# Layer norm: the first token tile's upper half is scaled on ScalarE and shifted on GpSimd, with ScalarE's output-projection heads and table preload moved

A Trainium2 kernel in raw Bass, reviewed for correctness before it was run.

## The reference

~~~python
import math
import jax, jax.numpy as jnp
from jax import lax
import numpy as np
D_MODEL = 1024
BATCH = 1
SEQ = 256
DEPTH = 2
ATTN_HEADS = 8
HEAD_DIM = 64
ATTN_WIDTH = ATTN_HEADS * HEAD_DIM
CONV_GROUPS = 8
CONV_WIDTH = D_MODEL - ATTN_WIDTH
CONV_KERNEL = 31
MIX_IN = 3 * ATTN_WIDTH + 2 * CONV_WIDTH
ROPE_THETA = 10000.0
MOBA_BLOCK = 256
MOBA_TOPK = 3
MOBA_Q_CHUNK = 32
PEER_HEADS = 8
PEER_NKEYS = 128
PEER_EXPERTS = PEER_NKEYS * PEER_NKEYS
PEER_QDIM = 256
PEER_HALF = PEER_QDIM // 2
PEER_TOPK = 16
PEER_TOK_CHUNK = 128
DEEPNORM_ALPHA = (2 * DEPTH) ** 0.25
DEEPNORM_BETA = (8 * DEPTH) ** -0.25
LN_EPS = 1e-5
kernel_name = "hymba_moba_conformer_peer_deepnorm"
def layer_norm(x, g, b):
    xf = x.astype(jnp.float32)
    mu = jnp.mean(xf, axis=-1, keepdims=True)
    xc = xf - mu
    var = jnp.mean(xc * xc, axis=-1, keepdims=True)
    y = xc * lax.rsqrt(var + LN_EPS) * g.astype(jnp.float32) + b.astype(jnp.float32)
    return y.astype(x.dtype)
def rope_tables(S):
    pos = jnp.arange(S, dtype=jnp.float32)
    inv = jnp.power(ROPE_THETA, -jnp.arange(0, HEAD_DIM, 2, dtype=jnp.float32) / HEAD_DIM)
    ang = pos[:, None] * inv[None, :]
    return jnp.cos(ang), jnp.sin(ang)
def apply_rope(t, cos, sin):
    tf = t.astype(jnp.float32)
    half = HEAD_DIM // 2
    t1, t2 = tf[..., :half], tf[..., half:]
    out = jnp.concatenate([t1 * cos - t2 * sin, t2 * cos + t1 * sin], axis=-1)
    return out.astype(t.dtype)
def split_heads(t, B, S):
    return t.reshape(B, S, ATTN_HEADS, HEAD_DIM).transpose(0, 2, 1, 3)
def moba_attention(q, k, v):
    B, H, S, Dh = q.shape
    nb = -(-S // MOBA_BLOCK)
    sp = nb * MOBA_BLOCK
    pad = ((0, 0), (0, 0), (0, sp - S), (0, 0))
    kb = jnp.pad(k, pad).reshape(B, H, nb, MOBA_BLOCK, Dh)
    vb = jnp.pad(v, pad).reshape(B, H, nb, MOBA_BLOCK, Dh)
    k_mean = jnp.mean(kb.astype(jnp.float32), axis=3)
    gate = jnp.einsum('bhsd,bhnd->bhsn', q.astype(jnp.float32), k_mean)
    q_blk = jnp.arange(S) // MOBA_BLOCK
    fully_past = jnp.arange(nb)[None, :] < q_blk[:, None]
    gate = jnp.where(fully_past, gate, -jnp.inf)
    n_sel = max(1, min(MOBA_TOPK, nb - 1))
    sel_score, sel_idx = lax.top_k(gate, n_sel)
    sel_valid = jnp.isfinite(sel_score)
    nc = S // MOBA_Q_CHUNK
    scale = HEAD_DIM ** -0.5
    b_ix = jnp.arange(B)[:, None, None, None]
    h_ix = jnp.arange(H)[None, :, None, None]
    def to_chunks(a):
        a = a.reshape(B, H, nc, MOBA_Q_CHUNK, *a.shape[3:])
        return jnp.moveaxis(a, 2, 0)
    def chunk_fn(args):
        q_c, idx_c, valid_c, start = args
        k_sel = kb[b_ix, h_ix, idx_c]
        v_sel = vb[b_ix, h_ix, idx_c]
        own = start // MOBA_BLOCK
        k_own = lax.dynamic_index_in_dim(kb, own, axis=2, keepdims=False)
        v_own = lax.dynamic_index_in_dim(vb, own, axis=2, keepdims=False)
        s_sel = jnp.einsum('bhqd,bhqrpd->bhqrp', q_c, k_sel,
                           preferred_element_type=jnp.float32) * scale
        s_sel = jnp.where(valid_c[..., None], s_sel, -jnp.inf)
        s_sel = s_sel.reshape(B, H, MOBA_Q_CHUNK, n_sel * MOBA_BLOCK)
        q_pos = start + jnp.arange(MOBA_Q_CHUNK)
        k_pos = own * MOBA_BLOCK + jnp.arange(MOBA_BLOCK)
        s_own = jnp.einsum('bhqd,bhpd->bhqp', q_c, k_own,
                           preferred_element_type=jnp.float32) * scale
        s_own = jnp.where(k_pos[None, :] <= q_pos[:, None], s_own, -jnp.inf)
        p = jax.nn.softmax(jnp.concatenate([s_sel, s_own], axis=-1), axis=-1).astype(v.dtype)
        p_sel = p[..., :n_sel * MOBA_BLOCK].reshape(B, H, MOBA_Q_CHUNK, n_sel, MOBA_BLOCK)
        p_own = p[..., n_sel * MOBA_BLOCK:]
        return (jnp.einsum('bhqrp,bhqrpd->bhqd', p_sel, v_sel)
                + jnp.einsum('bhqp,bhpd->bhqd', p_own, v_own))
    starts = jnp.arange(nc, dtype=jnp.int32) * MOBA_Q_CHUNK
    out = lax.map(chunk_fn, (to_chunks(q), to_chunks(sel_idx), to_chunks(sel_valid), starts))
    return jnp.moveaxis(out, 0, 2).reshape(B, H, S, Dh)
def conformer_conv(a, gate, w, b, g, beta):
    u = a * jax.nn.sigmoid(gate)
    u = lax.conv_general_dilated(u, w[:, None, :], window_strides=(1,),
                                 padding=[(CONV_KERNEL - 1, 0)],
                                 dimension_numbers=('NWC', 'WIO', 'NWC'),
                                 feature_group_count=CONV_WIDTH) + b
    return jax.nn.silu(layer_norm(u, g, beta))
def peer_ffn(x, w_q, sub_keys, u_tab, v_tab):
    B, S, D = x.shape
    q = (x @ w_q).reshape(B, S, PEER_HEADS, 2, PEER_HALF)
    s = jnp.einsum('bshcd,hckd->bshck', q, sub_keys, preferred_element_type=jnp.float32)
    top_s, top_i = lax.top_k(s, PEER_TOPK)
    comb = top_s[..., 0, :, None] + top_s[..., 1, None, :]
    comb = comb.reshape(B, S, PEER_HEADS, PEER_TOPK * PEER_TOPK)
    best_s, best_c = lax.top_k(comb, PEER_TOPK)
    i1 = jnp.take_along_axis(top_i[..., 0, :], best_c // PEER_TOPK, axis=-1)
    i2 = jnp.take_along_axis(top_i[..., 1, :], best_c % PEER_TOPK, axis=-1)
    expert = (i1 * PEER_NKEYS + i2).reshape(B, S, PEER_HEADS * PEER_TOPK)
    gates = jax.nn.softmax(best_s, axis=-1).reshape(B, S, PEER_HEADS * PEER_TOPK).astype(x.dtype)
    nc = S // PEER_TOK_CHUNK
    def to_chunks(a):
        a = a.reshape(B, nc, PEER_TOK_CHUNK, *a.shape[2:])
        return jnp.moveaxis(a, 1, 0)
    def chunk_fn(args):
        x_c, e_c, g_c = args
        u = u_tab[e_c]
        h = jax.nn.gelu(jnp.einsum('bcd,bced->bce', x_c, u), approximate=False)
        return jnp.einsum('bce,bced->bcd', g_c * h, v_tab[e_c])
    y = lax.map(chunk_fn, (to_chunks(x), to_chunks(expert), to_chunks(gates)))
    return jnp.moveaxis(y, 0, 1).reshape(B, S, D)
def setup_inputs(seed: int = 0) -> dict:
    key = jax.random.key(seed)
    ks = jax.random.split(key, 16)
    f32 = jnp.float32
    x = jax.random.normal(ks[0], (BATCH, SEQ, D_MODEL), f32)
    col_scale = jnp.concatenate([
        jnp.ones((2 * ATTN_WIDTH,), f32),
        jnp.full((ATTN_WIDTH,), DEEPNORM_BETA, f32),
        jnp.ones((2 * CONV_WIDTH,), f32)])
    w_in = jax.random.normal(ks[1], (DEPTH, D_MODEL, MIX_IN), f32) * D_MODEL ** -0.5 * col_scale
    conv_w = jax.random.normal(ks[2], (DEPTH, CONV_KERNEL, CONV_WIDTH), f32) * CONV_KERNEL ** -0.5
    conv_b = 0.01 * jax.random.normal(ks[3], (DEPTH, CONV_WIDTH), f32)
    conv_ln_g = 1.0 + 0.01 * jax.random.normal(ks[4], (DEPTH, CONV_WIDTH), f32)
    conv_ln_b = 0.01 * jax.random.normal(ks[5], (DEPTH, CONV_WIDTH), f32)
    w_out = jax.random.normal(ks[6], (DEPTH, D_MODEL, D_MODEL), f32) * D_MODEL ** -0.5 * DEEPNORM_BETA
    ln1_g = 1.0 + 0.01 * jax.random.normal(ks[7], (DEPTH, D_MODEL), f32)
    ln1_b = 0.01 * jax.random.normal(ks[8], (DEPTH, D_MODEL), f32)
    peer_wq = jax.random.normal(ks[9], (DEPTH, D_MODEL, PEER_HEADS * PEER_QDIM), f32) * D_MODEL ** -0.5
    peer_keys = jax.random.normal(ks[10], (DEPTH, PEER_HEADS, 2, PEER_NKEYS, PEER_HALF), f32) * PEER_HALF ** -0.5
    peer_u = jax.random.normal(ks[11], (DEPTH, PEER_EXPERTS, D_MODEL), f32) * D_MODEL ** -0.5
    peer_v = jax.random.normal(ks[12], (DEPTH, PEER_EXPERTS, D_MODEL), f32) * DEEPNORM_BETA
    ln2_g = 1.0 + 0.01 * jax.random.normal(ks[13], (DEPTH, D_MODEL), f32)
    ln2_b = 0.01 * jax.random.normal(ks[14], (DEPTH, D_MODEL), f32)
    return {"x": x, "w_in": w_in, "conv_w": conv_w, "conv_b": conv_b,
            "conv_ln_g": conv_ln_g, "conv_ln_b": conv_ln_b, "w_out": w_out,
            "ln1_g": ln1_g, "ln1_b": ln1_b, "peer_wq": peer_wq, "peer_keys": peer_keys,
            "peer_u": peer_u, "peer_v": peer_v, "ln2_g": ln2_g, "ln2_b": ln2_b}
def reference(x, w_in, conv_w, conv_b, conv_ln_g, conv_ln_b, w_out, ln1_g, ln1_b,
              peer_wq, peer_keys, peer_u, peer_v, ln2_g, ln2_b):
    B, S, _ = x.shape
    cos, sin = rope_tables(S)
    cuts = [ATTN_WIDTH, 2 * ATTN_WIDTH, 3 * ATTN_WIDTH, 3 * ATTN_WIDTH + CONV_WIDTH]
    for l in range(DEPTH):
        proj = x @ w_in[l]
        q, k, v, a, g = jnp.split(proj, cuts, axis=-1)
        q = apply_rope(split_heads(q, B, S), cos, sin)
        k = apply_rope(split_heads(k, B, S), cos, sin)
        attn = moba_attention(q, k, split_heads(v, B, S))
        attn = attn.transpose(0, 2, 1, 3).reshape(B, S, ATTN_WIDTH)
        conv = conformer_conv(a, g, conv_w[l], conv_b[l], conv_ln_g[l], conv_ln_b[l])
        mixed = jnp.concatenate([attn, conv], axis=-1) @ w_out[l]
        x = layer_norm(DEEPNORM_ALPHA * x + mixed, ln1_g[l], ln1_b[l])
        ffn = peer_ffn(x, peer_wq[l], peer_keys[l], peer_u[l], peer_v[l])
        x = layer_norm(DEEPNORM_ALPHA * x + ffn, ln2_g[l], ln2_b[l])
    return x
_drawn_inputs = setup_inputs
def setup_inputs(seed=0):
    import zlib
    import numpy as np
    out = dict(_drawn_inputs(seed))
    spreads = {}
    factors = {'conv_b': 2.841, 'conv_ln_g': 3.419, 'conv_ln_b': 3.476}
    for name, (base, spread) in spreads.items():
        noise = np.random.default_rng([zlib.crc32(name.encode()), seed]).standard_normal(out[name].shape)
        drawn = base * np.exp(spread * noise) if base else spread * noise
        out[name] = __import__('jax').numpy.asarray(drawn.astype(out[name].dtype))
    for name, factor in factors.items():
        out[name] = (out[name] * factor).astype(out[name].dtype)
    return out
~~~

## The kernel before

This version passed the check below.

Parts that the change does not touch are left out, as marked.

~~~python
from contextlib import ExitStack
import numpy as np
import concourse.bass as bass
from concourse import mybir
P = 128
SEQ, D, DEPTH = 256, 1024, 2
HEADS, DH = 8, 64
AW = HEADS * DH
CW = D - AW
TAPS = 31
PH, NK, TOPK = 8, 128, 16
HC = 2 * PH
ALPHA = (2 * DEPTH) ** 0.25
EPS = 1e-5
SCALE = DH ** -0.5
MASKED = -1e30
LOWEST = -3e38
TT = SEQ // P
KC = D // P
CT = CW // P
PAIRS = HEADS // 2
HALF = D // 2
# ... lines 23 to 28 left out
TILES = V0 + NK
RING = 4
HALF_TILES = U0 + NK - WQ0
UNITS = HALF_TILES // 2
RAW_RING, UNIT_SLOTS, UNIT_SEMS = 8, 8, 4
EARLY = 4
QP_BANKS = 3
BOUND_UNIT = 2.0 ** -26
LEAST = 2.0 ** -100
EXPONENT = 0x7F800000
LN_REACH = float(D) ** 0.5
HI_LEAD, LO_LEAD = 3, 2
WHI_LEAD, WLO_LEAD = 2, 1
GROUP = 8
GROUPS = SEQ // GROUP
GROUP_TILES = NK // 2 // GROUPS
TURN_GROUPS = RING // GROUP_TILES
TABLE_BLOCKS = 6
SHIFTS, SHIFTED = 4, 3
STRIP = P // SHIFTS
WINDOW = 288
TAP_STEPS = (2, 8, 8)
assert SHIFTS * TAP_STEPS[-1] == TAPS + 1
PE_SHARE = SHIFTS * TAP_STEPS[0]
REACH = [SHIFTS * (steps - 1) + SEQ for steps in TAP_STEPS]
assert max(REACH) + SHIFTS - 1 <= WINDOW
PER_CHUNK = TAPS + 3
TOTALS = CW // STRIP
DVE_TAPS = ((0, 0, 4, 3, 4, 4, 4, 3), (4, 6, 4, 6, 2, 0, 6, 4))
assert sum(map(sum, DVE_TAPS)) == 2 * TAPS - PE_SHARE
PROBS_RING = 4
TURNS = NK // RING
LAST = TURNS - 1
TOP_GROUPS = 4
SUM_BEHIND = 4
AT_START, AT_NORM = (20, 4), (0, 44)
AHEAD_CLOCK, AT_NORM_AHEAD = (5, 26), (0, 0)
KEEP_X = 5
SCORE_GROUPS = HC // TOP_GROUPS
PAIR_HEADS = 2
EXP_TURN, CHOSEN_TURN = 11, 13
G_TURN = TURNS // 2
A_RESTS = ((1, 1, 1, 1), (1, 1, 1, 0)) * 4
B_RESTS = ((1, 1, 1, 1),) * 4
C_RESTS = (0, 1, 0, 1, 0, 1, 0, 1) * 2
MATCH_SUMS = 4
V_TILES = NK // 2
V_GROUPS = V_TILES // RING
V_TURN = TURNS - V_GROUPS
V_RAW_GROUPS, V_SLOTS = 3, 4
V_RAW = V_RAW_GROUPS * RING
V_AHEAD = 2
X_ADDED_AT = (5, 6)
PARTS = 2
GATE_UNIT = 2.0 ** 15
SEG = NK // 2
WIDE, NARROW = 4, 4
WIDE_SUMS = WIDE * TOPK
SUMS = WIDE_SUMS + (TOPK - WIDE) * NARROW
assert (WIDE + 1) * (NARROW + 1) > TOPK
DVE_STEPS = 431
class Signal:
    def __init__(self, ctx, nc, name, per_layer, unit=1, primed=0):
        self.sem = ctx.enter_context(nc.semaphore(name))
# ... lines 93 to 114 left out
def build(nc, x_in, stream, keys_t, conv_p, ln_p, rope, causal, x1_dram, out):
    f32, f32r, u32, bf16, f16 = (mybir.dt.float32, mybir.dt.float32r, mybir.dt.uint32,
                                 mybir.dt.bfloat16, mybir.dt.float16)
    ALU, ACT = mybir.AluOpType, mybir.ActivationFunctionType
    X = mybir.AxisListType.X
    ds = bass.ds
    ctx = ExitStack()
    with ctx:
# ... lines 123 to 247 left out
        bank = [ctx.enter_context(nc.psum_tensor(f"bank{n}", [P, 512], f32)) for n in range(8)]
# ... lines 249 to 282 left out
        pool_setup = signal("pool_setup", 1)
        x_ready = signal("x_ready", 2 * TT, primed=2 * TT)
        first_summed = signal("first_tokens_summed", 2)
        half_summed = signal("second_tokens_half_summed", 2)
# ... lines 287 to 294 left out
        sc_ps = signal("scores_ps", HEADS)
        masks_made, eps_made = signal("masks_made", 3), signal("eps_made", 1)
        max_done, exp_done = signal("max_done", HEADS), signal("exp_done", 2 * HEADS)
        pr_done, pt_ps = signal("probs_done", HEADS), signal("probs_t_ps", HEADS)
        pt_done, pv_ps = signal("probs_t_done", HEADS), signal("pv_ps", PAIRS)
        mix_hi, mix_lo = signal("mixed_hi", PAIRS), signal("mixed_lo", PAIRS)
        mix_conv_hi, mix_conv = signal("mixed_conv_hi", CT), signal("mixed_conv", CT)
        acc_done, mean_ps = signal("conv_done", 1), signal("conv_mean_ps", 1)
        centred, sq_done = signal("conv_centred_done", 1), signal("conv_squares_done", 1)
        sums_ps, sums_out = signal("chunk_sums_ps", 2), signal("chunk_sums_out", 2)
        var_ps, var_done = signal("conv_var_ps", 1), signal("conv_var_done", 1)
        std_done, normed = signal("conv_std_done", 1), signal("conv_normed", CT)
        silu_done = signal("silu_done", CT)
        ln_meaned, ln_squared = signal("ln_mean", 2 * TT), signal("ln_squares", 2 * TT)
        ln_root = signal("ln_root", 2 * TT)
        x1_ready = signal("x1_ready", 2 * TT)
        x1_kept, x1_back = signal("x1_in_dram", TT, 16), signal("x1_back", TT, 16)
        u_kept = [signal(f"u_in_dram{n}", 1, 16) for n in range(SHIFTED)]
        shifted_in = [signal(f"shifted_u_in{n}", SHIFTS, 16) for n in range(SHIFTED)]
        four_taps_in = signal("four_taps_in", SHIFTS, 16)
        strips_summed = signal("strip_sums", SHIFTS - 1)
        spread_made, conv_ps = signal("spread_taps_made", SHIFTED), signal("conv_ps", SHIFTED)
        conv_out = signal("conv_ps_out", 2)
        qp_done, sp_ps = signal("peer_q_done", HC), signal("peer_scores_ps", TT * 4)
        s_done = signal("peer_scores_done", TT * 4)
        best_done, gate_exp = signal("best_done", 1), signal("gate_exp", 1)
        chosen, chosen_ps = signal("chosen", 1), signal("chosen_t_ps", TT)
        tables = signal("chosen_tables", TT)
        gelu_done = signal("gelu_done", NK, primed=RING)
        hot_done, gated_done = signal("onehots_done", 2 * GROUPS), signal("gated_done", 2 * GROUPS)
        blocks_made = signal("key_blocks_made", 5)
# ... lines 326 to 328 left out
        act_held = ctx.enter_context(nc.semaphore("act_held"))
        pe_held = ctx.enter_context(nc.semaphore("pe_held"))
        dve_held = ctx.enter_context(nc.semaphore("dve_held"))
        pool_held = ctx.enter_context(nc.semaphore("pool_held"))
        dve_steps = ctx.enter_context(nc.semaphore("dve_steps"))
# ... lines 334 to 363 left out
        def _(sp):
# ... lines 365 to 434 left out
            for t in range(TT):
                for c in range(2):
                    cols = slice(c * HALF, (c + 1) * HALF)
                    sp.wait_ge(*x_ready(DEPTH - 1, 2 * t + c + 1))
                    sp.dma_start(out[t * P:(t + 1) * P, cols], x[:, t, cols])\
                      .then_inc(*out_done.one)
            sp.wait_ge(*out_done(0, 2 * TT))
        @block.gpsimd
        def _(pool):
            nc.gpsimd.iota(iota[:, :], pattern=[[1, P]], base=0, channel_multiplier=0,
                           allow_small_or_imprecise_dtypes=True)
            nc.gpsimd.memset(ones[:, :], 1.0 / CW)
            nc.gpsimd.memset(tri_f[:, :], 0.0)
            nc.gpsimd.memset(ident[:, :], 0.0).then_inc(*pool_setup.one)
            pool.wait_ge(*pool_setup(0, 1))
            nc.gpsimd.affine_select(out=tri_f[:, :], in_=tri_f[:, :], compare_op=ALU.is_ge,
                                    fill=MASKED, base=0, pattern=[[-1, P]], channel_multiplier=1)
            nc.gpsimd.affine_select(out=ident[:, :], in_=ident[:, :], compare_op=ALU.not_equal,
                                    fill=1.0, base=0, pattern=[[-1, P]], channel_multiplier=1)\
              .then_inc(*consts_made.one)
            def diagonal(s):
                return ident[:, s * STRIP:(s + 1) * STRIP]
            pool.wait_ge(*consts_made(0, 1))
            nc.gpsimd.tensor_tensor(strip_sum[:, :], diagonal(0), diagonal(1), ALU.add)\
              .then_inc(*strips_summed.one)
            pool.wait_ge(*strips_summed(0, 1))
            nc.gpsimd.tensor_tensor(strip_part[:, :], strip_sum[:, :], diagonal(2), ALU.add)\
              .then_inc(*strips_summed.one)
            pool.wait_ge(*strips_summed(0, 2))
            nc.gpsimd.tensor_tensor(strip_sum[:, :], strip_part[:, :], diagonal(3), ALU.add)\
              .then_inc(*strips_summed.one)
            for layer in range(DEPTH):
                def unit_to_half(q):
                    slot = slice(q % UNIT_SLOTS, q % UNIT_SLOTS + 1)
                    pool.wait_ge(*bound_made(layer, q + 1))
                    nc.gpsimd.tensor_scalar(whole_number(to_half[:, slot]),
                                            whole_number(bound[:, slot]), -1.0, float(191 << 23),
                                            ALU.mult, ALU.add).then_inc(*unit_made.one)
                unit_to_half(0)
                pool.wait_ge(*peaks_found(layer, 2))
                nc.gpsimd.tensor_scalar(w_unit[:, 0:1], x_peak[:, 0:1], x_peak[:, 1:2], LEAST,
                                        ALU.add, ALU.max).then_inc(*w_made.one)
                nc.gpsimd.tensor_scalar(x_peak[:, 2:3], x_peak[:, 0:1], LN_REACH, x_peak[:, 1:2],
                                        ALU.mult, ALU.add).then_inc(*x_unit.one)
                pool.wait_ge(*x_unit(layer, 1))
                nc.gpsimd.tensor_scalar(x_peak[:, 3:4], x_peak[:, 2:3], LEAST, None, ALU.max)\
                  .then_inc(*x_unit.one)
                pool.wait_ge(*x_power(layer, 1))
                nc.gpsimd.tensor_scalar(whole_number(x_peak[:, 5:6]), whole_number(x_peak[:, 4:5]),
                                        -1.0, float(268 << 23), ALU.mult, ALU.add)\
                  .then_inc(*x_unit.one)
                nc.gpsimd.tensor_scalar(x_peak[:, 6:7], x_peak[:, 4:5], 2.0 ** -15, None,
                                        ALU.mult).then_inc(*x_unit.one)
                pool.wait_ge(*x_unit(layer, 4))
                nc.gpsimd.tensor_scalar(x_peak[:, 7:8], whole_number(x_peak[:, 6:7]),
                                        float(-63 << 23), None, ALU.add).then_inc(*x_unit.one)
                pool.wait_ge(*x_unit(layer, 5))
                for q in range(UNITS):
                    if q:
                        unit_to_half(q)
                    slot = slice(q % UNIT_SLOTS, q % UNIT_SLOTS + 1)
                    nc.gpsimd.tensor_scalar(whole_number(from_half[:, slot]),
                                            whole_number(bound[:, slot]), x_peak[:, 7:8], None,
                                            ALU.add).then_inc(*back_made.one)
                pool.wait_ge(*reach_made(layer, 1))
                nc.gpsimd.tensor_scalar(w_unit[:, 3:4], whole_number(w_unit[:, 1:2]), -1.0,
                                        float(309 << 23), ALU.mult, ALU.add).then_inc(*w_made.one)
                pool.wait_ge(*u_top(layer, 1))
                pool.wait_ge(*w_made(layer, 2))
                nc.gpsimd.tensor_scalar(w_unit[:, 4:5], whole_number(w_unit[:, 2:3]), -1.0,
                                        w_unit[:, 3:4], ALU.mult, ALU.add).then_inc(*w_made.one)
                pool.wait_ge(*w_made(layer, 3))
                nc.gpsimd.tensor_scalar(whole_number(w_unit[:, 5:6]), w_unit[:, 4:5],
                                        float(250 << 23), float(1 << 23), ALU.min, ALU.max)\
                  .then_inc(*w_made.one)
                pool.wait_ge(*w_made(layer, 4))
                nc.gpsimd.tensor_scalar(w_unit[:, 6:7], w_unit[:, 5:6], 1.0 / GATE_UNIT, None,
                                        ALU.mult).then_inc(*w_made.one)
                nc.gpsimd.tensor_scalar(w_unit[:, 7:8], whole_number(w_unit[:, 5:6]), -1.0,
                                        float(190 << 23), ALU.mult, ALU.add)\
                  .then_inc(*w_made.one)
                def w_rest(i, j):
                    pool.wait_ge(*whi_done(layer, RING * i + (j + 1)))
                    nc.gpsimd.tensor_tensor(
                        ws[:, j, 1, :], h[:, ds(i * (RING * SEQ) + j * SEQ, SEQ)],
                        ws[:, j, 0, :].bitcast(f32), ALU.subtract).then_inc(*wlo_done.one)
                def half_w_rest(b):
                    pool.wait_ge(*whi_done(layer, b + 1))
                    nc.gpsimd.tensor_tensor(
                        w_half[:, b % RING, 1, :], h[:, b * SEQ:(b + 1) * SEQ],
                        w_half[:, b % RING, 0, :], ALU.subtract).then_inc(*wlo_done.one)
                def v_scale(g):
                    if g == 0:
                        pool.wait_ge(*w_made(layer, 6))
                    pool.wait_ge(*v_bound_made(layer, g + 1))
                    nc.gpsimd.tensor_scalar(whole_number(v_to_half[:, v_slot(g)]),
                                            whole_number(v_bound[:, v_slot(g)]), -1.0,
                                            float(191 << 23), ALU.mult, ALU.add)\
                      .then_inc(*v_made.one)
                    nc.gpsimd.tensor_scalar(whole_number(v_back[:, v_slot(g)]),
                                            whole_number(v_bound[:, v_slot(g)]), w_unit[:, 7:8],
                                            None, ALU.add).then_inc(*v_back_made.one)
                with pool.Fori(0, V_TURN - V_AHEAD) as i:
                    for j in range(RING):
                        w_rest(i, j)
                for i in range(V_TURN - V_AHEAD, TURNS):
                    for j in range(RING):
                        if i < V_TURN:
                            w_rest(i, j)
                        else:
                            half_w_rest(RING * i + j)
                        g = i - (V_TURN - V_AHEAD) - 1
                        if j == 0 and 0 <= g < V_GROUPS:
                            v_scale(g)
        @block.scalar
        def _(act):
            act.wait_ge(*consts_made(0, 1))
            for _ in range(RING):
                act.sem_inc(gelu_done.sem, 1)
            for layer in range(DEPTH):
                def head(turn, j, following=False):
                    turn, j = turn + j // RING, j % RING
                    after = 0
                    if following:
                        after = (HALF_TILES + V_TILES) // RING
                    elif turn >= WQ0 // RING:
                        after = HALF_TILES // RING
                    act.wait_ge(*raw_in[j](layer, turn - after + 1))
                    act.wait_ge(*tile_used(layer, RING * turn + (j - RING + 1)))
                    nc.scalar.activation(hi[:, j, :], raw[:, j, :], ACT.Copy).then_inc(*hi_done.one)
                def slot_of(f):
                    return slice(f // 2 % UNIT_SLOTS, f // 2 % UNIT_SLOTS + 1)
                def half_head(f):
                    n = WQ0 + f
                    act.wait_ge(*unit_made(layer, f // 2 + 1))
                    act.wait_ge(*tile_used(layer, n - RING + 1 if f else WO0))
                    nc.scalar.activation(half_parts(n)[:, 0, :], raw_of(f), ACT.Copy,
                                         scale=to_half[:, slot_of(f)]).then_inc(*hi_done.one)
                def square(q):
                    if q:
# ... lines 575 to 579 left out
                def next_head(f):
                    if f < HALF_TILES:
                        half_head(f)
                    else:
                        head(0, WQ0 + f)
                def x_head(layer, done, t, c):
                    act.wait_ge(*xt_ps(layer, done + 2 * t + c + 1))
                    src = ring_banks[2 * t + c][:, :].rearrange("p (k t) -> p k t", k=4)
                    here = slice(4 * c, 4 * c + 4), 0, slice(t * P, (t + 1) * P)
                    if done:
                        act.wait_ge(*x_unit(layer, 4))
                        nc.scalar.activation(xt_half[:, here[0], here[1], here[2]], src, ACT.Copy,
                                             scale=x_peak[:, 5:6]).then_inc(*xt_hi.one)
                    else:
                        nc.scalar.activation(xt[:, here[0], here[1], here[2]], src, ACT.Copy)\
                          .then_inc(*xt_hi.one)
                def root(which, t):
                    act.wait_ge(*ln_meaned(layer, TT * which + t + 1))
                    nc.scalar.activation(ln_spare[:, :], res[:, t, :], ACT.Square,
                                         bias=ln_mean[:, t:t + 1],
                                         accum_out=ln_squares[:, t:t + 1])\
                      .then_inc(*ln_squared.one)
                    act.wait_ge(*ln_squared(layer, TT * which + t + 1))
                    nc.scalar.activation(ln_std[:, t:t + 1], ln_squares[:, t:t + 1], ACT.Sqrt,
                                         scale=1.0 / D, bias=eps[:, :]).then_inc(*ln_root.one)
                if layer == 0:
                    act.wait_ge(*eps_made(0, 1))
                if layer == 0:
                    head(0, AG0)
                    x_head(0, 0, 0, 0)
                x_head(layer, 0, 0, 1)
                x_head(layer, 0, 1, 0)
                x_head(layer, 0, 1, 1)
                for n in range(AG0 + (2 if layer else 1), AG0 + HI_LEAD):
                    head(0, n)
                def qk_transposed(c):
                    act.wait_ge(*qk_ps(layer, c + 1))
                    pairs = slice(2 * (c % 2), 2 * (c % 2) + 2)
                    src = acc_banks[c][:, :].rearrange("p (k t) -> p k t", k=2)
                    nc.scalar.activation((q_t, k_t)[c // 2][:, pairs, :], src, ACT.Copy)\
                      .then_inc(*qk_done.one)
                def kept_columns(n, s=0, width=WINDOW):
# ... lines 622 to 633 left out
                for n in range(AG0, QKV0):
                    head(0, n + HI_LEAD)
                    c = (n - AG0) // 2
                    if (n - AG0) % 2:
# ... lines 638 to 646 left out
                def conv_from_ps(c):
                    act.wait_ge(*conv_ps(layer, c))
                    nc.scalar.activation(acc[:, c, :], conv_banks[c][:, 0:SEQ], ACT.Identity,
                                         scale=1.0, bias=conv_sb[:, c, TAPS:TAPS + 1])\
                      .then_inc(*conv_out.one)
                for m in range(KC):
                    head(0, QKV0 + m + HI_LEAD)
                    if m == 0:
                        keep_u(2)
# ... lines 656 to 662 left out
                    if m == KC - 1:
                        qk_transposed(0)
                        qk_transposed(1)
                def sums_from_ps(which):
                    act.wait_ge(*sums_ps(layer, which + 1))
                    nc.scalar.activation(chunk_sums[:, which, :],
                                         sums_bank[:, which * SEQ:(which + 1) * SEQ], ACT.Copy)\
# ... lines 670 to 676 left out
                def probs_transposed(g):
                    act.wait_ge(*pt_ps(layer, g + 1))
                    nc.scalar.activation(p_t[:, g % PROBS_RING, :], pt_bank[:, 0:3 * P], ACT.Copy)\
                      .then_inc(*pt_done.one)
                def pv_heads(pair):
                    act.wait_ge(*pv_ps(layer, pair + 1))
                    nc.scalar.activation(mixed[:, pair, 0, :], pv_bank[:, 0:SEQ], ACT.Copy)\
                      .then_inc(*mix_hi.one)
                def exps(g):
                    act.wait_ge(*max_done(layer, g + 1))
                    slot = g % PROBS_RING
                    for t, (c0, c1) in enumerate(((0, P), (P, 3 * P))):
                        nc.scalar.activation(pr[:, slot, c0:c1], score_banks[g % 2][:, c0:c1],
                                             ACT.Exp, scale=SCALE,
                                             bias=neg_max[:, 2 * g + t:2 * g + t + 1],
                                             accum_out=row_sum[:, 2 * g + t:2 * g + t + 1])\
                          .then_inc(*exp_done.one)
                nc.scalar.preload_act_table(ACT.Sqrt)
                act.wait_ge(*centred(layer, 1))
                nc.scalar.activation(sq[:, :, :], xc[:, :, :], ACT.Square)\
                  .then_inc(*sq_done.one)
                sums_from_ps(1)
                head(0, WO0)
                act.wait_ge(*var_done(layer, 1))
                nc.scalar.activation(rstd[:, 0, :], rstd[:, 1, :], ACT.Sqrt)\
                  .then_inc(*std_done.one)
                nc.scalar.preload_act_table(ACT.Silu)
                qk_transposed(2)
                qk_transposed(3)
                def conv_high(c):
                    act.wait_ge(*silu_done(layer, c + 1))
                    nc.scalar.activation(mixed[:, PAIRS + c, 0, :], sq[:, c, :], ACT.Copy)\
                      .then_inc(*mix_conv_hi.one)
                for c in range(CT):
                    act.wait_ge(*normed(layer, c + 1))
                    nc.scalar.activation(sq[:, c, :], xc[:, c, :], ACT.Silu,
                                         bias=conv_sb[:, c, TAPS + 2:TAPS + 3],
                                         scale=conv_sb[:, c, TAPS + 1:TAPS + 2])\
                      .then_inc(*silu_done.one)
                    if c == 1:
                        conv_high(0)
                nc.scalar.preload_act_table(ACT.Exp)
                exps(0)
                act.wait_ge(*tile_used(layer, WO0))
                for t in range(TT):
                    nc.scalar.activation(v_sb[:, t, :], bank[4 + t][:, :], ACT.Copy)\
                      .then_inc(*v_done.one)
                exps(1)
                head(0, WO0 + 1)
                probs_transposed(0)
                conv_high(1)
                probs_transposed(1)
                conv_high(2)
                head(0, WO0 + 2)
                exps(2)
                exps(3)
                conv_high(3)
                probs_transposed(2)
                pv_heads(0)
                head(0, WO0 + 3)
                probs_transposed(3)
                head(0, WO0 + 4)
                exps(4)
                exps(5)
                probs_transposed(4)
                pv_heads(1)
                head(0, WO0 + 5)
                probs_transposed(5)
                head(0, WO0 + 6)
                exps(6)
                exps(7)
                nc.scalar.preload_act_table(ACT.Sqrt)
                probs_transposed(6)
                pv_heads(2)
                head(0, WO0 + 7)
                probs_transposed(7)
                act.dma_start(keys_sb[:, :, :], keys_t[ds(layer * P, P), :]).then_inc(*keys_in.one)
                square(0)
                pv_heads(PAIRS - 1)
                half_head(0)
                square(1)
                root(0, 0)
                half_head(1)
                x_head(layer, 4, 0, 0)
                root(0, 1)
                x_head(layer, 4, 0, 1)
                x_head(layer, 4, 1, 0)
                x_head(layer, 4, 1, 1)
                half_head(2)
                square(2)
                def score_group(c):
                    for t in range(TT):
                        act.wait_ge(*sp_ps(layer, TT * c + t + 1))
                        at = (t * HC + c * TOP_GROUPS) * NK
                        nc.scalar.activation(s_sb[:, at:at + TOP_GROUPS * NK],
                                             ring_banks[(TT * c + t) % 4][:, :], ACT.Copy)\
                          .then_inc(*s_done.one)
                def query_out(n):
                    act.wait_ge(*tile_used(layer, n + 1))
                    act.wait_ge(*back_made(layer, (n - WQ0) // 2 + 1))
                    nc.scalar.activation(qp_t[:, n - WQ0, :], acc_banks[(n - WQ0) % QP_BANKS][:, 0:SEQ],
                                         ACT.Copy, scale=from_half[:, slot_of(n - WQ0)])\
                      .then_inc(*qp_done.one)
                for n in range(WQ0, U0):
# ... lines 781 to 790 left out
                    if n == WQ0 + KEEP_X:
                        act.wait_ge(*x1_ready(layer, 2 * TT))
                        for t in range(TT):
                            act.dma_start(x1_dram[t * P:(t + 1) * P, :], x[:, t, :])\
                               .then_inc(*x1_kept.one)
                    if n > WQ0 and (n - WQ0) % TOP_GROUPS == 0:
                        score_group((n - WQ0) // TOP_GROUPS - 1)
                nc.scalar.preload_act_table(ACT.Gelu)
                def gelu(b):
                    f = U0 - WQ0 + b
                    act.wait_ge(*tile_used(layer, U0 + b + 1))
                    act.wait_ge(*back_made(layer, f // 2 + 1))
                    nc.scalar.activation(h[:, b * SEQ:(b + 1) * SEQ],
                                         ring_banks[b % RING][:, 0:SEQ], ACT.Gelu,
                                         scale=from_half[:, slot_of(f)]).then_inc(*gelu_done.one)
                def next_square(b):
                    f = U0 - WQ0 + b
# ... lines 808 to 845 left out
                def w_head(i, j):
                    i, j = i + j // RING, j % RING
                    act.wait_ge(*tile_used(layer, RING * i + (V0 + j - RING + 1)))
                    nc.scalar.activation(ws[:, j, 0, :], h[:, ds(i * (RING * SEQ) + j * SEQ, SEQ)],
                                         ACT.Copy).then_inc(*whi_done.one)
                def first_w_heads():
                    act.wait_ge(*w_done(layer, GROUPS))
                    act.wait_ge(*squared(layer, UNITS))
                    for b in range(WHI_LEAD):
                        nc.scalar.activation(ws[:, b, 0, :], h[:, b * SEQ:(b + 1) * SEQ],
                                             ACT.Copy).then_inc(*whi_done.one)
                u_turn(LAST, before_last=first_w_heads)
                def v_turn(i):
# ... lines 859 to 861 left out
                def half_v_head(m):
                    n, g, slot = v_place(m)
                    act.wait_ge(*v_made(layer, g + 1))
                    act.wait_ge(*tile_used(layer, n - RING + 1))
                    nc.scalar.activation(half_w[:, slot, 0, :], v_raw_of(m), ACT.Copy,
                                         scale=v_to_half[:, v_slot(g)]).then_inc(*hi_done.one)
                def half_w_head(b):
                    act.wait_ge(*tile_used(layer, V0 + b - RING + 1))
                    nc.scalar.activation(w_half[:, b % RING, 0, :], h[:, b * SEQ:(b + 1) * SEQ],
                                         ACT.Copy).then_inc(*whi_done.one)
                def v_square(g, pair):
                    k = 2 * g + pair
# ... lines 874 to 884 left out
                def v_window(i, j):
# ... lines 886 to 890 left out
                    if b + HI_LEAD < V_TILES:
                        head(0, V0 + b + HI_LEAD)
                    elif b + HI_LEAD < NK:
                        half_v_head(b + HI_LEAD - V_TILES)
# ... lines 895 to 907 left out
                        v_window(i, j)
                act.wait_ge(*x1_kept(layer, TT))
                for t in range(TT):
                    act.dma_start(x[:, t, :], x1_dram[t * P:(t + 1) * P, :]).then_inc(*x1_back.one)
                act.wait_ge(*wlo_done(layer, SEG))
                act.wait_ge(*g_ps(layer, 2 * GROUPS))
                act.dma_start(ln2_g[:, :], ln_p[ds(layer * 4 + 2, 1), :].to_broadcast([P, D]))\
                   .then_inc(*ln2_in.one)
                act.dma_start(ln2_b[:, :], ln_p[ds(layer * 4 + 3, 1), :].to_broadcast([P, D]))\
                   .then_inc(*ln2_in.one)
                for i in range(V_TURN, TURNS):
                    for j in range(RING):
                        v_window(i, j)
                nc.scalar.preload_act_table(ACT.Sqrt)
                root(1, 0)
                if layer + 1 < DEPTH:
                    head(0, TILES + AG0, True)
                    head(0, TILES + AG0 + 1, True)
                    x_head(layer + 1, 0, 0, 0)
                root(1, 1)
        @block.vector
        def _(dve):
            vec = nc.vector
            dve.wait_ge(*consts_made(0, 1))
            for n, half in enumerate((0, 0, 1, 0, 1)):
                vec.tensor_copy(key_block[:, n], iota[:, half * SEG:(half + 1) * SEG])\
                   .then_inc(*blocks_made.one)
            dve.wait_ge(*blocks_made(0, 5))
            for _ in range(2):
                dve.sem_inc(w_done.sem, 1)
            vec.memset(eps[:, :], EPS).then_inc(*eps_made.one)
            vec.memset(sums_of[:, :], BOUND_UNIT).then_inc(*sums_made.one)
# ... lines 940 to 942 left out
            for layer in range(DEPTH):
# ... lines 944 to 984 left out
                def v_sums_out(g, t):
# ... lines 986 to 996 left out
                    for c in range(2):
                        here, src = v_sum[:, t, c * HALF:(c + 1) * HALF], v_accs(g)[t][c][:, :]
                        if g < 0:
                            vec.tensor_copy(here, src).then_inc(*v_out.one)
# ... lines 1001 to 1026 left out
                def layer_norm(which, gain, shift, last):
                    halves = [slice(c * HALF, (c + 1) * HALF) for c in range(2)]
                    def summed(t, c):
                        cols, sums = halves[c], acc_banks[2 * t + c][:, :]
                        if which:
                            step(vec.scalar_tensor_tensor(
                                res[:, t, cols], sums, v_back[:, v_slot(V_GROUPS - 1)],
                                v_sum[:, t, cols], ALU.mult, ALU.add,
                                accum_out=ln_sum[:, 2 * t + c:2 * t + c + 1]))
                        else:
                            step(vec.scalar_tensor_tensor(
                                res[:, t, cols], x[:, t, cols], ALPHA, sums, ALU.mult, ALU.add,
                                accum_out=ln_sum[:, 2 * t + c:2 * t + c + 1]))
                    def centred_gain(t):
                        step.settle()
                        vec.tensor_scalar(ln_mean[:, t:t + 1], ln_sum[:, 2 * t:2 * t + 1],
                                          ln_sum[:, 2 * t + 1:2 * t + 2], -1.0 / D,
                                          ALU.add, ALU.mult).then_inc(*ln_meaned.one)
                        dve.wait_ge(*ln_meaned(layer, TT * which + t + 1))
                        for cols in halves:
                            step(vec.scalar_tensor_tensor(
                                x[:, t, cols], res[:, t, cols], ln_mean[:, t:t + 1],
                                gain[:, cols], ALU.add, ALU.mult))
                    def scaled_shift(t):
                        dve.wait_ge(*ln_root(layer, TT * which + t + 1))
                        step(vec.reciprocal(ln_rstd[:, t:t + 1], ln_std[:, t:t + 1]))
                        step.settle()
                        for cols in halves:
                            vec.scalar_tensor_tensor(
                                x[:, t, cols], x[:, t, cols], ln_rstd[:, t:t + 1],
                                shift[:, cols], ALU.mult, ALU.add).then_inc(*last.one)
                    dve.wait_ge(*first_summed(layer, which + 1))
                    summed(0, 0)
                    summed(0, 1)
                    centred_gain(0)
                    dve.wait_ge(*half_summed(layer, which + 1))
                    summed(1, 0)
                    scaled_shift(0)
                    dve.wait_ge(*tile_used(layer, (WQ0, TILES)[which]))
                    summed(1, 1)
                    centred_gain(1)
                    scaled_shift(1)
                if layer == 0:
                    rest(0, AG0)
                    x_rests(0)
                    for t in range(TT):
                        dve.wait_ge(*x_loaded[t](0, 1))
                        dve.sem_inc(*x_ready.one)
                        dve.sem_inc(*x_ready.one)
                else:
                    x_rests(0)
# ... lines 1078 to 1520 left out
        def _(pe):
# ... lines 1522 to 1527 left out
            for layer in range(DEPTH):
# ... lines 1529 to 1695 left out
                def qkv_tile(n):
                    for t in range(TT):
                        qkv_half(n, t)
                def sums_of_chunks(which, src):
                    cols = slice(which * SEQ, (which + 1) * SEQ)
                    for c in range(CT):
                        last = mm(sums_bank[c * STRIP:(c + 1) * STRIP, cols], ones[:, 0:STRIP],
                                  src[:, c, :], start=True, stop=True)
                    last.then_inc(*sums_ps.one)
                def total_of_chunks(which, done):
                    pe.wait_ge(*sums_out(layer, which + 1))
                    mm(total_bank[:, which * SEQ:(which + 1) * SEQ], ones[:, :],
                       chunk_sums[:, which, :], start=True, stop=True).then_inc(*done.one)
                for m in range(KC):
                    if m % 4 == 0:
# ... lines 1711 to 1937 left out
def kernel(x, w_in, conv_w, conv_b, conv_ln_g, conv_ln_b, w_out, ln1_g, ln1_b,
# ... lines 1939 to 1942 left out
    L = DEPTH
# ... lines 1944 to 1961 left out
    args = [nc.dram_tensor(f"in_{name}", a.shape, mybir.dt.float32, kind="ExternalInput").ap()
            for name, a in arrays.items()]
    result = nc.dram_tensor("result", (SEQ, D), mybir.dt.float32, kind="ExternalOutput").ap()
    x1_dram = nc.dram_tensor("x1_kept", (SEQ, D), mybir.dt.float32, kind="Internal").ap()
# ... lines 1966 to 1969 left out
~~~

## The change

The tail of each layer norm is a serial run of VectorE passes. For the first token tile, the change keeps the lower 512 columns on VectorE. It gives the upper 512 to ScalarE, which multiplies by `ln_rstd`, and to GpSimd, which adds the shift, with `ln_inverse` and `ln_scaled` as hand-overs. Two ScalarE weight heads are issued earlier and the Sqrt table preload later, so that ScalarE reaches the norm with less work in front of it.

~~~diff
--- before.py
+++ after.py
@@ -306,8 +306,9 @@
         std_done, normed = signal("conv_std_done", 1), signal("conv_normed", CT)
         silu_done = signal("silu_done", CT)
         ln_meaned, ln_squared = signal("ln_mean", 2 * TT), signal("ln_squares", 2 * TT)
         ln_root = signal("ln_root", 2 * TT)
+        ln_inverse, ln_scaled = signal("ln_inverse_made", 2), signal("ln_scaled", 2)
         x1_ready = signal("x1_ready", 2 * TT)
         x1_kept, x1_back = signal("x1_in_dram", TT, 16), signal("x1_back", TT, 16)
         u_kept = [signal(f"u_in_dram{n}", 1, 16) for n in range(SHIFTED)]
         shifted_in = [signal(f"shifted_u_in{n}", SHIFTS, 16) for n in range(SHIFTED)]
@@ -463,8 +464,12 @@
             pool.wait_ge(*strips_summed(0, 2))
             nc.gpsimd.tensor_tensor(strip_sum[:, :], strip_part[:, :], diagonal(3), ALU.add)\
               .then_inc(*strips_summed.one)
             for layer in range(DEPTH):
+                def shift_upper(which, shift, last):
+                    pool.wait_ge(*ln_scaled(layer, which + 1))
+                    nc.gpsimd.tensor_tensor(x[:, 0, HALF:], x[:, 0, HALF:], shift[:, HALF:], ALU.add)\
+                      .then_inc(*last.one)
                 def unit_to_half(q):
                     slot = slice(q % UNIT_SLOTS, q % UNIT_SLOTS + 1)
                     pool.wait_ge(*bound_made(layer, q + 1))
                     nc.gpsimd.tensor_scalar(whole_number(to_half[:, slot]),
@@ -495,8 +500,10 @@
                     slot = slice(q % UNIT_SLOTS, q % UNIT_SLOTS + 1)
                     nc.gpsimd.tensor_scalar(whole_number(from_half[:, slot]),
                                             whole_number(bound[:, slot]), x_peak[:, 7:8], None,
                                             ALU.add).then_inc(*back_made.one)
+                    if q == 0:
+                        shift_upper(0, ln1_b, x1_ready)
                 pool.wait_ge(*reach_made(layer, 1))
                 nc.gpsimd.tensor_scalar(w_unit[:, 3:4], whole_number(w_unit[:, 1:2]), -1.0,
                                         float(309 << 23), ALU.mult, ALU.add).then_inc(*w_made.one)
                 pool.wait_ge(*u_top(layer, 1))
@@ -545,8 +552,9 @@
                             half_w_rest(RING * i + j)
                         g = i - (V_TURN - V_AHEAD) - 1
                         if j == 0 and 0 <= g < V_GROUPS:
                             v_scale(g)
+                shift_upper(1, ln2_b, x_ready)
         @block.scalar
         def _(act):
             act.wait_ge(*consts_made(0, 1))
             for _ in range(RING):
@@ -601,8 +609,12 @@
                       .then_inc(*ln_squared.one)
                     act.wait_ge(*ln_squared(layer, TT * which + t + 1))
                     nc.scalar.activation(ln_std[:, t:t + 1], ln_squares[:, t:t + 1], ACT.Sqrt,
                                          scale=1.0 / D, bias=eps[:, :]).then_inc(*ln_root.one)
+                def scale_upper(which):
+                    act.wait_ge(*ln_inverse(layer, which + 1))
+                    nc.scalar.activation(x[:, 0, HALF:], x[:, 0, HALF:], ACT.Copy,
+                                         scale=ln_rstd[:, 0:1]).then_inc(*ln_scaled.one)
                 if layer == 0:
                     act.wait_ge(*eps_made(0, 1))
                 if layer == 0:
                     head(0, AG0)
@@ -737,26 +749,27 @@
                 probs_transposed(3)
                 head(0, WO0 + 4)
                 exps(4)
                 exps(5)
+                head(0, WO0 + 5)
                 probs_transposed(4)
                 pv_heads(1)
-                head(0, WO0 + 5)
+                head(0, WO0 + 6)
                 probs_transposed(5)
-                head(0, WO0 + 6)
                 exps(6)
                 exps(7)
-                nc.scalar.preload_act_table(ACT.Sqrt)
                 probs_transposed(6)
                 pv_heads(2)
                 head(0, WO0 + 7)
                 probs_transposed(7)
                 act.dma_start(keys_sb[:, :, :], keys_t[ds(layer * P, P), :]).then_inc(*keys_in.one)
                 square(0)
                 pv_heads(PAIRS - 1)
+                nc.scalar.preload_act_table(ACT.Sqrt)
                 half_head(0)
                 square(1)
                 root(0, 0)
+                scale_upper(0)
                 half_head(1)
                 x_head(layer, 4, 0, 0)
                 root(0, 1)
                 x_head(layer, 4, 0, 1)
@@ -919,8 +932,9 @@
                     for j in range(RING):
                         v_window(i, j)
                 nc.scalar.preload_act_table(ACT.Sqrt)
                 root(1, 0)
+                scale_upper(1)
                 if layer + 1 < DEPTH:
                     head(0, TILES + AG0, True)
                     head(0, TILES + AG0 + 1, True)
                     x_head(layer + 1, 0, 0, 0)
@@ -1050,9 +1064,13 @@
                     def scaled_shift(t):
                         dve.wait_ge(*ln_root(layer, TT * which + t + 1))
                         step(vec.reciprocal(ln_rstd[:, t:t + 1], ln_std[:, t:t + 1]))
                         step.settle()
-                        for cols in halves:
+                        if t == 0:
+                            dve.sem_inc(*ln_inverse.one)
+                        else:
+                            dve.wait_ge(*last(layer, 2))
+                        for cols in halves if t else halves[:1]:
                             vec.scalar_tensor_tensor(
                                 x[:, t, cols], x[:, t, cols], ln_rstd[:, t:t + 1],
                                 shift[:, cols], ALU.mult, ALU.add).then_inc(*last.one)
                     dve.wait_ge(*first_summed(layer, which + 1))
~~~

## The check

The check is the build for the chip, then a run in the instruction-level simulator with its race detector on. The run must end, and the outputs must be finite and agree with the reference within bounds. The ways it can end:

A. it passes
B. a data race: two accesses to the same memory (SBUF, PSUM or DRAM) that nothing orders, a PSUM bank conflict among them
C. a semaphore race: a wait that different increments can meet, or an increment or clear that is not ordered with a wait and can change what the wait sees
D. deadlock or hang: instructions wait on each other for ever, whether the build finds the cycle, the simulator stops, or the run times out
E. NaN or inf turns up in an output or on the way
F. wrong values: finite, but they differ from the reference by more than the check allows
G. a read of memory that was never written or still holds another tile's data, or an access out of bounds
H. the build refuses the kernel: no space, an operand or instruction that the hardware rules do not allow, or a check of the builder such as low-precision accumulation
I. the chip stops the program with an error

## The review, before the run

**Producers of `last` (`x1_ready`, `x_ready`).** This deserves the least trust. Before the change all four increments of a norm came from VectorE in the order (t0,c0), (t0,c1), (t1,c0), (t1,c1), so a wait for `2 * t + c + 1` named one half exactly.

Now (t0,c0) is signalled by VectorE's `scalar_tensor_tensor(...).then_inc(*last.one)`. (t0,c1) is signalled by GpSimd's `tensor_tensor(...).then_inc(*last.one)` in `shift_upper`.

Their common ancestor is `dve.sem_inc(*ln_inverse.one)`, which VectorE issues before its lower-half instruction. From there VectorE does the lower half while ScalarE and then GpSimd do the upper half. Nothing orders GpSimd's increment after VectorE's.

The new `dve.wait_ge(*last(layer, 2))` protects counts 2, 3 and 4. Both t=0 increments are in before VectorE adds t=1's. Count 1 is not protected.

**Consumers at count 1.** SP has `sp.wait_ge(*x_ready(DEPTH - 1, 2 * t + c + 1))` and then sends `x[:, t, cols]`. At t=0, c=0 it waits for the base plus 1 and reads `x[:, 0, 0:512]`, which VectorE writes. GpSimd's increment can meet that wait while VectorE is still writing.

The PE transposes behind `xt_ps(layer, done + 2 * t + c + 1)` are hidden. They very likely wait the same way on `x1_ready`, which would put the first ambiguous wait in layer 0.

By time VectorE should win: about 0.6 µs for 512 fp32 elements, against a ScalarE pass plus a GpSimd two-input add, well over 1 µs. The values would probably be right. A detector that judges by ordering rather than by time should still object. The existing code keeps `raw_in[j]`, `x_loaded[t]` and `u_kept[n]` as separate semaphores, which fits such a rule.

**Data hand-over of the upper half.** `step.settle()` stands before the `ln_inverse` increment, so the reciprocal and both `centred_gain(0)` writes have landed before ScalarE reads. ScalarE to GpSimd goes through `ln_scaled`. Safe.

**`ln_rstd[:, 0:1]` reuse.** ScalarE's read reaches VectorE again through `ln_scaled`, GpSimd and `last(layer, 2)`, before the next norm rewrites it. Safe.

**`ln1_b`, `ln2_b` on GpSimd.** The loads are ordered if VectorE waits for them before the norm, as it must for its own reads. A later reload is safe if it follows a full `x1_ready` or `x_ready` count. Probably safe.

**Counts.** `ln_inverse` and `ln_scaled` get two increments per layer and are waited at `which + 1`. `last` still gets four per norm. The number of `step` calls is unchanged, so `DVE_STEPS = 431` holds.

**Deadlock on GpSimd.** `shift_upper(0)` sits after q=0's `back_made` and before `unit_to_half(1)`. ScalarE needs only `unit_made` 1 for `half_head(0)`, and the second unit first at `half_head(2)`, after `scale_upper(0)`. `x_power` must already come before the norm ends, because `root(0, 1)` follows an `x_head` that waits for `x_unit` 4. No cycle is visible. `shift_upper(1)` follows all of GpSimd's `half_w_rest` work. Safe.

**Moved heads.** `head(0, WO0 + 5)` waits for `tile_used` WO0+2, now before `probs_transposed(4)` and `pv_heads(1)`. `head(0, WO0 + 6)` waits for WO0+3, now before `probs_transposed(5)`. The old order already had `head(0, WO0 + 6)` before `pv_heads(2)`, so the PE does not take the attention pairs first in plain order. If convolution chunks come first, the four `conv_high` calls are already done. The PE order is hidden, so some hang risk remains.

**Table preload.** Between the old and new place stand copies and squares, which the Trainium skill's ScalarE page, "ScalarE: Activation LUTs", lists as cheap (copy) or does not tie to Sqrt. Sqrt is loaded before `root(0, 0)`. Safe.

**Numerics and shapes.** Multiply then add in fp32 on [128, 512], no PSUM operand for GpSimd. The result should be equal or within rounding.

Chances: A 0.13, B 0.12, C 0.63, D 0.08, E 0.005, F 0.015, G 0.005, H 0.01, I 0.005.

Forecast: C

## The result

The version failed with a semaphore race.

~~~text
SemaphoreRace: PE (I-10807) waits for semaphore $192 x1_ready >= 1, which can be met by DVE (I-6576) (incremented it to 1) and also by Pool (I-1369) (incremented it to 2): on hardware the wait may pass after either.
~~~

## The repair

A later version passed the same check. Against the failing version:

~~~diff
--- before.py
+++ after.py
@@ -461,18 +461,19 @@
             pool.wait_ge(*strips_summed(0, 1))
             nc.gpsimd.tensor_tensor(strip_part[:, :], strip_sum[:, :], diagonal(2), ALU.add)\
               .then_inc(*strips_summed.one)
             pool.wait_ge(*strips_summed(0, 2))
             nc.gpsimd.tensor_tensor(strip_sum[:, :], strip_part[:, :], diagonal(3), ALU.add)\
               .then_inc(*strips_summed.one)
             for layer in range(DEPTH):
                 def shift_upper(which, shift, last):
                     pool.wait_ge(*ln_scaled(layer, which + 1))
+                    pool.wait_ge(*last(layer, 1))
                     nc.gpsimd.tensor_tensor(x[:, 0, HALF:], x[:, 0, HALF:], shift[:, HALF:], ALU.add)\
                       .then_inc(*last.one)
                 def unit_to_half(q):
                     slot = slice(q % UNIT_SLOTS, q % UNIT_SLOTS + 1)
                     pool.wait_ge(*bound_made(layer, q + 1))
                     nc.gpsimd.tensor_scalar(whole_number(to_half[:, slot]),
                                             whole_number(bound[:, slot]), -1.0, float(191 << 23),
                                             ALU.mult, ALU.add).then_inc(*unit_made.one)
                 unit_to_half(0)
~~~

## Why

**The fault.** The change gives one counting semaphore two unordered writers. Before it, VectorE made all four increments of `last` in a norm. Count 1 could only mean "tile 0, lower half written", count 2 "tile 0, upper half written", and so on. A single engine's program order made the count a name for the half.

After the change VectorE makes the first tile's lower-half increment only (`halves[:1]`, `.then_inc(*last.one)`). GpSimd makes the upper-half one in `shift_upper`, again with `.then_inc(*last.one)`.

**The order of events** for `x1_ready` in layer 0, which starts at 0:

1. VectorE finishes the reciprocal, settles, and issues `dve.sem_inc(*ln_inverse.one)`.
2. From there two branches run. VectorE writes `x[:, 0, 0:512]` and increments.
3. ScalarE waits for `ln_inverse`, scales `x[:, 0, HALF:]` and increments `ln_scaled`. GpSimd waits for that, adds the shift and increments.

Nothing leads from VectorE's write in step 2 to GpSimd's increment in step 3. Either can bring the semaphore from 0 to 1.

The message says this. PE waits for `x1_ready >= 1`. In this run VectorE brought it to 1 and Pool to 2, but Pool's increment could have met the wait too. The detector objects to the missing order, although the simulated order was the wanted one.

**Why only count 1.** The change adds `dve.wait_ge(*last(layer, 2))` before the two t=1 instructions with which VectorE increments `last`. Both t=0 increments must have landed before VectorE adds the third. A wait for 2 therefore needs both increments, and waits for 3 and 4 have only VectorE left to meet them. Only the first count leaves open which half has been written.

**The repair.** One line, `pool.wait_ge(*last(layer, 1))`, stands in `shift_upper` before the GpSimd add. GpSimd has made no increment of that norm when it waits, and VectorE is held at count 2 before t=1. Only VectorE's lower-half instruction can meet this wait. GpSimd's increment is then always the second, and the order 1, 2, 3, 4 again names the halves.

This is a cure: it adds the missing order and does not merely quiet the check. It opens no cycle, because VectorE's lower-half instruction follows its own `sem_inc`, on which `ln_scaled` already depends, with no further wait between the two. Its cost is that the add, which needs no data from the lower half, may start a little later.

`shift_upper` is called with both `x1_ready` and `x_ready`, so the same line covers the second norm. There SP waits with `x_ready(DEPTH - 1, 2 * t + c + 1)`, at t=0, c=0 for the first count of that norm. The message names only `x1_ready`. That `x_ready` had the same race is read from the code, not run.

**What has nothing to do with it.** The moved `head(0, WO0 + 5)` and `head(0, WO0 + 6)`, the later `preload_act_table(ACT.Sqrt)`, `scale_upper`, the `ln_inverse` and `ln_scaled` counts and the VectorE wait for 2 stand unchanged in the version that passed. They cause neither a deadlock nor wrong values there.

**What is not settled.** The PE instruction itself is left out above. That it reads the lower half of tile 0 is inferred from `x_head(layer, 4, 0, 0)`, which waits for `xt_ps` at the first count after the earlier four.

## On a chip

The semaphore on a chip has no means of telling the two increments apart, so if GpSimd's came first, PE or SP could read `x[:, 0, 0:512]` before VectorE had written it, and the result would be silently wrong. By the timings in the Trainium skill (pages "VectorE: DVE Perf Modes", "ScalarE: Activation LUTs" and "GPSIMD Engine Reference") VectorE's one pass should normally beat a ScalarE pass followed by a GpSimd add, so harm would be rare. This rests on the code and those timings; no chip run is shown.

## The review in hindsight

The review was right, in letter and in cause. The deciding step was to list the writers of `last` and look for the point where their paths part: "Their common ancestor is `dve.sem_inc(*ln_inverse.one)`". It then tested each count on its own and found that `dve.wait_ge(*last(layer, 2))` "protects counts 2, 3 and 4" while "Count 1 is not protected". The tool's message is about exactly that count.

It also kept timing apart from ordering. It estimated that VectorE would win the race, which matches the run, where VectorE made the semaphore 1, and still expected a detector that judges by ordering to object. It guessed that the hidden PE waits on `x1_ready` would be the first ambiguous ones in layer 0, and the message confirms that.

The doubts it left open, the moved heads above all, are closed by the passing version, which keeps those lines. No real flaw in the reasoning shows.

## What to carry to other kernels

When work is split off to a second engine and both engines increment the same semaphore, check every count that anyone waits for: whether more than one set of increments can reach it. A wait that closes the group, like the one for 2 here, does not by itself order the counts inside the group. Look for an order that chains the second producer behind the first producer's increment, as this repair adds. A run in which the wanted engine came first proves nothing about the order.
